# A change to a kernel

A Trainium2 kernel in Tile for eight cores. Each change is traced through the code before it is run; then its result is given, and at the end why.

## The inputs

From the reference program:

~~~python
D_MODEL = 1024
BATCH = 1
SEQ = 2048
DEPTH = 1
DEC_BATCH = 1
DEC_SEQ = 512
PAST_LEN = 128
N_META = 16
EPS = 1e-6
CONV_WIDTH = 3 * D_MODEL // 8
CONV_HEADS = 6
POOL_GROUPS = 4
POOL_WINDOWS = (2, 4, 8, 16)
POOL_WIDTH = 3 * D_MODEL // 8
POOL_GROUP_DIM = POOL_WIDTH // POOL_GROUPS
FOURIER_HEADS = 4
FOURIER_WIDTH = D_MODEL - CONV_WIDTH - POOL_WIDTH
FOURIER_HEAD_DIM = FOURIER_WIDTH // FOURIER_HEADS
MIX_WIDTH = CONV_WIDTH + POOL_WIDTH + FOURIER_WIDTH
IN_WIDTH = 3 * CONV_WIDTH + POOL_WIDTH + FOURIER_WIDTH
D_FF = -(-8 * D_MODEL // (3 * 256)) * 256
kernel_name = "hymba_conv_pool_fourier_encoder"
_drawn_inputs = setup_float32
def setup_float32(seed: int = 0) -> dict:
    key = jax.random.key(0)
    ks = jax.random.split(key, 16)
    f32 = jnp.float32
    nrm = lambda k, shape, s: jax.random.normal(k, shape, f32) * s
    return {
        "x_prompt": nrm(ks[0], (BATCH, SEQ, D_MODEL), 1.0),
        "x_sample": nrm(ks[1], (DEC_BATCH, DEC_SEQ, D_MODEL), 1.0),
        "meta_tokens": nrm(ks[2], (N_META, D_MODEL), 1.0),
        "norm1_g": 1.0 + nrm(ks[3], (DEPTH, D_MODEL), 0.02),
        "w_in": nrm(ks[4], (DEPTH, D_MODEL, IN_WIDTH), D_MODEL ** -0.5),
        "conv_w": nrm(ks[5], (DEPTH, 3, CONV_WIDTH), 3 ** -0.5),
        "pool_w": nrm(ks[6], (DEPTH, POOL_GROUPS, POOL_GROUP_DIM, POOL_GROUP_DIM), POOL_GROUP_DIM ** -0.5),
        "pool_scale": 1.0 + nrm(ks[7], (DEPTH, POOL_WIDTH), 0.1),
        "mix_g": 1.0 + nrm(ks[8], (DEPTH, MIX_WIDTH), 0.02),
        "w_out": nrm(ks[9], (DEPTH, MIX_WIDTH, D_MODEL), MIX_WIDTH ** -0.5),
        "norm2_g": 1.0 + nrm(ks[10], (DEPTH, D_MODEL), 0.02),
        "w_gate_up": nrm(ks[11], (DEPTH, D_MODEL, 2 * D_FF), D_MODEL ** -0.5),
        "w_down": nrm(ks[12], (DEPTH, D_FF, D_MODEL), D_FF ** -0.5),
        "final_g": 1.0 + nrm(ks[13], (D_MODEL,), 0.02),
    }
def setup_float32(seed=0):
    import zlib
    import numpy as np
    out = dict(_drawn_inputs(seed))
    spreads = {}
    factors = {'norm1_g': 2.941, 'mix_g': 3.879, 'norm2_g': 5.215, 'final_g': 2.739}
    for name, (base, spread) in spreads.items():
        noise = np.random.default_rng([zlib.crc32(name.encode()), seed]).standard_normal(out[name].shape)
        drawn = base * np.exp(spread * noise) if base else spread * noise
        out[name] = __import__('jax').numpy.asarray(drawn.astype(out[name].dtype))
    for name, factor in factors.items():
        out[name] = (out[name] * factor).astype(out[name].dtype)
    return out
def setup_inputs():
    return {k: jnp.asarray(v).astype(jnp.bfloat16) for k, v in setup_float32(0).items()}
~~~

## The kernel

This version passes the check below. Parts that the changes do not touch are left out, as marked.

~~~python
from contextlib import ExitStack
import ml_dtypes
import numpy as np
import concourse.bass as bass
from concourse import mybir
from concourse.libnrt import (
    TRN2_NUM_CORES_PER_NODE,
    PhysicalAddress,
    get_dma_mask_from_physical,
    logical_to_physical_core_id,
)
BF = mybir.dt.bfloat16
F32 = mybir.dt.float32
ACTF = mybir.ActivationFunctionType
ALU = mybir.AluOpType
D = 1024
LP, LS = 2064, 528
NP_, NS = 128, 32
# ... lines 19 to 24 stand in the diff
NDFF = 2816
# ... lines 26 to 73 stand in the diff
        return np.cos(ang) / np.sqrt(length), np.sin(ang) / np.sqrt(length)
    for r in range(8):
        k = NP_ * r + 1 + np.arange(KP)
        ks = NS * r + 1 + np.arange(KS)
        for s in range(8):
            c, q = cs(NP_ * s + 1 + np.arange(128), k, LP)
# ... lines 80 to 92 stand in the diff
def _head_tables():
    a = np.arange(64)
    ang = 2 * np.pi * ((a[:, None] * a[None, :]) % 64) / 64
    out = np.zeros((128, 3, 128))
    for h in range(2):
        s = slice(64 * h, 64 * h + 64)
        out[s, 0, s] = np.cos(ang) / 8
# ... lines 100 to 106 stand in the diff
    out = np.zeros((8, 128, 4, NB), np.float64)
    for r in range(8):
# ... lines 109 to 119 stand in the diff
            dst[j] = (0, NP_ * r + 16 + j)
            dst[NG + j] = (1, LP - 1 - NP_ * r - j)
        for j in range(NS):
            dst[NP_ + j] = (2, NS * r + 16 + j)
            dst[NG + NP_ + j] = (3, LS - 1 - NS * r - j)
        for g, win in enumerate((2, 4, 8, 16)):
            left, right = win // 2, win - 1 - win // 2
            full = np.zeros((K_IN + 384, NT))
            for o, (seg, n) in dst.items():
                last = (LP if seg < 2 else LS) - 1
                lo, hi = max(n - left, 0), min(n + right, last)
                for m in range(lo, hi + 1):
                    full[where[(seg, m)], o] = 1.0 / (hi - lo + 1)
                full[where[(seg, n)], o] -= 1.0
            assert not full[:K_IN].any()
            full = full[K_IN:]
            c = 0
            used = np.zeros_like(full)
            for q, o0, w in BANDS:
                out[r, :, g, c:c + w] = full[128 * q:128 * q + 128, o0:o0 + w]
                used[128 * q:128 * q + 128, o0:o0 + w] = 1
                c += w
            assert not (full * (1 - used)).any()
    return out
# ... lines 144 to 150 stand in the diff
    return np.concatenate(parts, axis=2).astype(ml_dtypes.bfloat16)
TS0 = 8 * 2 * KP
T00 = TS0 + 8 * 2 * KS
HD0 = T00 + 2 * KN
BD0 = HD0 + 384
TABW = BD0 + 4 * NB
NODE = TRN2_NUM_CORES_PER_NODE
POOL_PIECES = ((0, 0, 0, 96, 0), (1, 1, 0, 32, 96), (2, 1, 32, 64, 0), (3, 2, 0, 64, 64), (4, 2, 64, 32, 0), (5, 3, 0, 96, 32))
def kernel(tc, ins, outs):
    nc = tc.nc
    sync, gp, dve, act, pe = nc.sync, nc.gpsimd, nc.vector, nc.scalar, nc.tensor
    groups = [list(range(8))]
    x, xs = ins["x_prompt"][0], ins["x_sample"][0]
    meta = ins["meta_tokens"]
    w_in, w_out = ins["w_in"][0], ins["w_out"][0]
    w_gu, w_dn = ins["w_gate_up"][0], ins["w_down"][0]
    c_perm = nc.inline_tensor(_static_perm(), name="c_perm")
    c_edge = nc.inline_tensor(_edge_perm(), name="c_edge")
    c_tab = nc.inline_tensor(_mixer_tables(), name="c_tab")
    with ExitStack() as top:
        per = top.enter_context(tc.sbuf_pool(name="per", bufs=1))
        gup = top.enter_context(tc.sbuf_pool(name="gup", bufs=5))
        psp = top.enter_context(tc.psum_pool(name="psp", bufs=8))
        def ps_tile():
            return psp.tile([128, 512], F32, name="ps")
        early = ExitStack()
# ... lines 177 to 200 stand in the diff
        def rows(src, v, lo, hi, n):
# ... lines 202 to 231 stand in the diff
        tab = ea.tile([128, TABW], BF, name="tab")
# ... lines 233 to 252 stand in the diff
        g1 = per.tile([128, 8], F32, name="g1")
        dve.tensor_copy(g1[:], g1ps[:, 0:8])
        def spread():
# ... lines 256 to 274 stand in the diff
            return pairview(t, A_O, S_O, NP_, NS, 0)
        tps = []
# ... lines 277 to 283 stand in the diff
                    pe.matmul(tp[:, c0:c0 + w], T[i][0:n, 128 * k:128 * k + 128], p, start=(q == 0), stop=(q == len(moves) - 1))
        head = [ps_tile() for _ in range(4)]
        for part in ((0,), (1,)):
            for k in range(4):
                transpose(head[k], k, part)
        for k in range(8):
# ... lines 290 to 299 stand in the diff
            if k == 3:
                hl = e1.tile([128, 4, 2], BF, name="hl")
                hlb = e1.tile([128, 4, 2, 128], BF, name="hlb")
                gp.tensor_copy(hl[:, :, 0], ms[:])
                gp.tensor_tensor(hl[:, :, 1], ms[:], hl[:, :, 0], op=ALU.subtract)
                gp.tensor_copy(hlb[:], hl[:].unsqueeze(3).to_broadcast([128, 4, 2, 128]))
        for k in (4, 5, 6, 7):
            xf_main(k)
        rps = ps_tile()
# ... lines 309 to 322 stand in the diff
        act.copy(gcol[:], gps[:, 0:36])
        gmix, g2, gfin, pscale, cw = gcol[:, 0:8], gcol[:, 8:16], gcol[:, 16:24], gcol[:, 24:27], gcol[:, 27:36]
        def cin(t):
            return pairview(t, A_O, S_O, NP_ + 2, NS + 2, 1)
        def cpk(t):
            v = t[:, 0:328].rearrange("p (g c) -> p g c", g=2)
            return v[:, :, 0:130], v[:, :, 130:164]
        Ro = ea.tile([128, NT], F32, name="Ro")
        for o, i in zip(outview(Ro), inview(R)):
            gp.tensor_copy(o, i)
        Rc2 = ea.tile([128, 328], F32, name="Rc2")
        for o, i in zip(cpk(Rc2), cin(R)):
            dve.tensor_tensor(o, i, i, op=ALU.mult)
        s1.close()
        e2 = early.enter_context(tc.sbuf_pool(name="e2", bufs=2, reuse_waits="tile"))
        mixin = ea.tile([128, 8, NT], F32, name="mixin")
        def conv_mm(ps, w, t):
            (om, os_) = cpk(ps)
            for k in range(8):
                im, is_ = cin(xg[:, k])
                wk_ = w[:, k, 128 * t:128 * t + 128]
                pe.matmul(om, wk_, im, start=(k == 0), stop=False)
                pe.matmul(os_, wk_, is_, start=False, stop=(k == 7))
        ys = []
        for k in range(8):
            for o, i in zip(outview(xo[:, k]), inview(xT[:, k])):
                gp.tensor_copy(o, i)
        pxas = {}
        def conv_xa(t):
            pxas[t] = ps_tile()
            conv_mm(pxas[t], w_xa, t)
        def conv_tile(t):
            conv_xa(t)
            conv_rest(t)
        def conv_rest(t):
            pxa = pxas[t]
            v = e2.tile([128, 332], F32, name="v")
            dve.tensor_tensor(v[:, 0:328], pxa[:, 0:328], Rc2[:], op=ALU.mult)
            pgc = ps_tile()
            conv_mm(pgc, w_gc, t)
            dve.tensor_tensor(v[:, 0:328], pgc[:, 0:328], v[:, 0:328], op=ALU.mult)
            y = e2.tile([128, 2, 162], F32, name="y")
            act.activation(y[:], v[:, 0:328].rearrange("p (g c) -> p g c", g=2)[:, :, 1:163], ACTF.Copy, scale=cw[:, 3 + t:4 + t])
            pl = v[:].rearrange("p (g c) -> p g c", g=2)[:, :, 0:162]
            pr = v[:, 2:326].rearrange("p (g c) -> p g c", g=2)
            dve.scalar_tensor_tensor(y[:], pl, cw[:, t:t + 1], y[:], op0=ALU.mult, op1=ALU.add)
            dve.scalar_tensor_tensor(y[:], pr, cw[:, 6 + t:7 + t], y[:], op0=ALU.mult, op1=ALU.add)
            yr = ea.tile([128, NT], F32, name=f"yr{t}")
            om, os_ = outview(yr)
            rm, rs = outview(Ro)
            gp.tensor_tensor(om, y[:, :, 0:NP_], rm, op=ALU.mult)
            gp.tensor_tensor(os_, y[:, :, 130:162], rs, op=ALU.mult)
            ys.append(yr)
        conv_xa(0)
        rtps = ps_tile()
        TOK = ((0, 128), (B_O, 128), (F_IN, 96), (K_IN, 128), (K_IN + 128, 128), (K_IN + 256, 128))
        for q, (c0, w) in enumerate(TOK):
            for h in range(2):
                pe.matmul(rtps[0:w, q:q + 1], Rp[:, h, c0:c0 + w], ones[0:1, 0:1], start=(q + h == 0), stop=(q + h == 6))
        rt = ea.tile([128, 7], F32, name="rt")
        dve.tensor_copy(rt[:, 0:2], rtps[:, 0:2])
        dve.tensor_copy(rt[0:96, 2:3], rtps[0:96, 2:3])
        dve.tensor_copy(rt[:, 3:6], rtps[:, 3:6])
        dve.tensor_scalar(rt[:, 6:7], rt[:, 1:2], -1.0, None, op0=ALU.mult)
        pay = ea.tile([128, 768], BF, name="pay")
        dve.memset(pay[96:128, 512:768], 0.0)
        xa_s = ea.tile([128, 256], F32, name="xa_s")
        act.activation(xa_s[:], xab[:, 0:256], ACTF.Copy, scale=rt[:, 0:1])
        dve.scalar_tensor_tensor(pay[:, 0:256], xab[:, 256:512], rt[:, 1:2], xa_s[:], op0=ALU.mult, op1=ALU.add)
        act.activation(pay[0:96, 512:768], xd[0:96, 0:256], ACTF.Copy, scale=rt[0:96, 2:3])
        dve.scalar_tensor_tensor(pay[:, 256:512], xab[:, 256:512], rt[:, 6:7], xa_s[:], op0=ALU.mult, op1=ALU.add)
        rec = ea.tile([128, 8, 768], BF, name="rec")
        with tc.collective(replica_groups=groups, shared_outs=[rec[:]], sems=1) as cc:
# ... lines 396 to 402 stand in the diff
        for h in range(2):
            sync.dma_start(out=wout[:, :, 512 * h:512 * h + 512], in_=wo_src[:, :, 512 * h:512 * h + 512])
        gu_src = w_gu.rearrange("(k p) c -> p k c", p=128)
        gut = []
        def load_gu(i):
            t = gup.tile([128, 8, 512], BF, name="gu")
            if i < 5:
                dve.tensor_copy(t[0:1, 0, 0:512:256], pay[0:1, 0:2])
            sync.dma_start(out=t[:, :, 0:256], in_=gu_src[:, :, 256 * i:256 * i + 256])
            sync.dma_start(out=t[:, :, 256:512], in_=gu_src[:, :, NDFF + 256 * i:NDFF + 256 * i + 256])
            gut.append(t)
        for i in range(5):
            load_gu(i)
        conv_rest(0)
        xp = ea.tile([128, 3, 384], BF, name="xp")
# ... lines 418 to 424 stand in the diff
        dd = ea.tile([96, 4, NT], BF, name="dd")
        for g in range(4):
            ps = ps_tile()
            c = BD0 + g * NB
            for q, (k0, o0, w) in enumerate(BANDS):
                pe.matmul(ps[0:96, o0:o0 + w], xp[:, k0, 96 * g:96 * g + 96], tab[:, c:c + w],
                          start=(q == 0), stop=(q == len(BANDS) - 1))
                c += w
            (act.copy if g % 2 else dve.tensor_copy)(dd[:, g], ps[0:96, 0:NT])
        mixb = ea.tile([128, 8, NT], BF, name="mixb")
        def square(t):
            sqm = e2.tile([128, NT], F32, name="sqm", bufs=3)
            act.activation(sqm[:], mixin[:, t], ACTF.Square)
            return sqm
        def total(eng, sq):
            for s in sq[1:-1]:
                eng.tensor_tensor(sq[0][:], sq[0][:], s[:], op=ALU.add)
            out = e2.tile([128, NT], BF, name="sqt")
            eng.tensor_tensor(out[:], sq[0][:], sq[-1][:], op=ALU.add)
            return out
        def branch_norm(lo, hi, sqt, width):
            ps = ps_tile()
            pe.matmul(ps[:, 0:NT], ones[:, 0:128], sqt[:], start=True, stop=True)
            rr = ea.tile([128, NT], F32, name=f"rr{lo}")
            rstd(rr[:], ps[:, 0:NT], 1.0 / width)
            for t in range(lo, hi):
                dve.scalar_tensor_tensor(mixb[:, t], mixin[:, t], gmix[:, t:t + 1], rr[:], op0=ALU.mult, op1=ALU.mult)
        psq = []
        for j in range(3):
            ps = ps_tile()
            for h in range(2):
                q = 2 * j + h
                pe.matmul(ps[:, 0:NT], pw[:, q, :], dd[:, POOL_PIECES[q][1], :], start=(h == 0), stop=(h == 1))
            act.activation(mixin[:, 3 + j], ps[:, 0:NT], ACTF.Copy, scale=pscale[:, j:j + 1])
            psq.append(square(3 + j))
        def gate_b(t):
            ps = ps_tile()
            om, os_ = outview(ps)
            for k in range(8):
                im, is_ = inview(xg[:, k])
                w = w_gb[:, k, 128 * t:128 * t + 128]
                pe.matmul(om, w, im, start=(k == 0), stop=False)
                pe.matmul(os_, w, is_, start=False, stop=(k == 7))
            dve.tensor_tensor(mixin[:, t], ps[:, 0:NT], ys[t][:], op=ALU.mult)
        gate_b(0)
# ... lines 470 to 476 stand in the diff
            f0 = 128 * ft
            pe.matmul(ps[:, 0:2 * KN], rec[0:96, 0, 512 + f0:512 + f0 + 128], tab[0:96, T00:HD0], start=True, stop=False)
            for s in range(8):
                pe.matmul(ps[:, 0:KP], rec[:, s, f0:f0 + 128], tmv[:, s, 0:KP], start=False, stop=False)
# ... lines 481 to 487 stand in the diff
        gate_b(1)
        fsq = []
        for ft in range(2):
            ps = ps_tile()
            for q, c0 in ((0, 0), (1, KN)):
                for o0, w, cin0, tab_i in ((0, NP_, 15, (0, 2)), (NP_, NS, KP + 15, (0, 2)),
                                           (NG, NP_, 0, (0, 1)), (NG + NP_, NS, KP, (0, 1))):
                    pe.matmul(ps[:, o0:o0 + w], hv[:, tab_i[q], :], csd[:, ft, c0 + cin0:c0 + cin0 + w],
                              start=(q == 0 and o0 == 0), stop=(q == 1 and o0 == NG + NP_))
            act.copy(mixin[:, 6 + ft], ps[:, 0:NT])
            fsq.append(square(6 + ft))
        gate_b(2)
        fsq = total(dve, fsq)
        asq = total(dve, [square(t) for t in range(3)])
        h2 = per.tile([128, 8, NT], F32, name="h2")
        hg = per.tile([128, 8, NT], BF, name="hg")
        sq2 = per.tile([128, 4, NT], F32, name="sq2")
        wk2 = early.enter_context(tc.sbuf_pool(name="wk2", bufs=2))
        sq2b = per.tile([128, NT], BF, name="sq2b")
        pss = {j: ps_tile() for j in range(6)}
        def wo_mm(j, part):
            for k in part:
                pe.matmul(pss[j][:, 0:NT], wout[:, k, 128 * j:128 * j + 128], mixb[:, k], start=(k == 3), stop=(k == 2))
        def finish_h2(j):
            dve.tensor_tensor(h2[:, j], pss[j][:, 0:NT], xo[:, j], op=ALU.add)
            act.activation(hg[:, j], h2[:, j], ACTF.Copy, scale=g2[:, j:j + 1])
        def sq_h2(j):
            if j < 4:
                act.activation(sq2[:, j], h2[:, j], ACTF.Square)
            else:
                t = wk2.tile([128, NT], F32, name="sqj")
                act.activation(t[:], h2[:, j], ACTF.Square)
                dve.tensor_tensor(sq2[:, j - 4], sq2[:, j - 4], t[:], op=ALU.add)
            if j == 5:
                dve.tensor_tensor(sq2[:, 0], sq2[:, 0], sq2[:, 1], op=ALU.add)
            if j == 7:
                dve.tensor_tensor(sq2[:, 2], sq2[:, 2], sq2[:, 3], op=ALU.add)
                dve.tensor_tensor(sq2b[:], sq2[:, 0], sq2[:, 2], op=ALU.add)
        for j in range(6):
            wo_mm(j, (3, 4, 5))
            if j == 0:
                branch_norm(6, 8, fsq, 256)
            if j == 4:
                branch_norm(0, 3, asq, 384)
        for j in range(6):
            wo_mm(j, (6, 7))
        for j in range(6):
            wo_mm(j, (0, 1, 2))
            finish_h2(j)
        for j in range(3):
            sq_h2(j)
        for j in (6, 7):
            pss[j] = ps_tile()
            wo_mm(j, (3, 4, 5, 6, 7, 0, 1, 2))
            finish_h2(j)
            sq_h2(j - 3)
        for j in (5, 6, 7):
            sq_h2(j)
        early.close()
        late = top.enter_context(tc.sbuf_pool(name="late", bufs=1, reuse_waits="tile"))
        wk = top.enter_context(tc.sbuf_pool(name="wk", bufs=3, reuse_waits="tile"))
        wdn = late.tile([128, NF, D], BF, name="wdn")
        wd_src = w_dn.rearrange("(k p) c -> p k c", p=128)
        def load_dn(a, b):
            sync.dma_start(out=wdn[:, a:b, :], in_=wd_src[:, a:b, :])
        for i in range(5, NF // 2):
            load_dn(4 * (i - 5), min(4 * (i - 4), NF))
            load_gu(i)
        r2 = late.tile([128, NT], F32, name="r2")
        def norm2():
            ps = ps_tile()
            pe.matmul(ps[:, 0:NT], ones[:, 0:128], sq2b[:], start=True, stop=True)
            rstd(r2[:], ps[:, 0:NT], 1.0 / D)
        actT = late.tile([128, NF, NT], BF, name="actT")
        def swiglu(f, pg, pu):
            gs = wk.tile([128, NT], F32, name="gs")
            dve.tensor_tensor(gs[:], pg[:, 0:NT], r2[:], op=ALU.mult)
            sg = wk.tile([128, NT], BF, name="sg")
            act.activation(sg[:], gs[:], ACTF.Silu)
            us = wk.tile([128, NT], BF, name="us")
            dve.tensor_tensor(us[:], pu[:, 0:NT], r2[:], op=ALU.mult)
            dve.tensor_tensor(actT[:, f], sg[:], us[:], op=ALU.mult)
# ... lines 570 to 584 left out
        def ch(t, ci):
            if ci < 2:
                return t[:, NG * ci:NG * ci + 128]
            return t.rearrange("p (g c) -> p g c", g=2)[:, :, 128:NG]
        orecs = [late.tile([128, 8, D], BF, name=f"orec_{ci}") for ci in range(3)]
        with tc.collective(replica_groups=groups, shared_outs=[o[:, 1:8, :] for o in orecs], sems=10) as cc:
            for ci, n in enumerate((128, 128, 64)):
                h3 = late.tile([128, 8, 128], BF, name=f"h3_{ci}")
                sq3 = late.tile([128, 8, 128], BF, name=f"sq3_{ci}")
                for j in range(8):
                    ps = ps_tile()
                    acc_out = ps[:, 0:n]
# ... lines 597 to 601 left out
                    if ci == 0:
                        dve.tensor_tensor(h3f[:, 0:n], ps[:, 0:n], h2[:, j, 0:128], op=ALU.add)
                    elif ci == 1:
                        dve.tensor_tensor(h3f[:, 0:n][:, ::-1], ps[:, 0:n], h2[:, j, NG:NG + 128], op=ALU.add)
                    else:
                        dve.tensor_tensor(h3f[:, 0:32], ps[:, 0:32], h2[:, j, 128:NG], op=ALU.add)
                        dve.tensor_tensor(h3f[:, 32:64][:, ::-1], ps[:, 32:64], h2[:, j, NG + 128:NT], op=ALU.add)
                    act.activation(sq3[:, j, :n], h3f[:, :n], ACTF.Square)
                    dve.tensor_scalar(h3[:, j, :n], h3f[:, :n], gfin[:, j:j + 1], None, op0=ALU.mult)
# ... lines 611 to 614 left out
                rstd(rr[0:n], rp[0:n, 0:1], 1.0 / D)
                ob = orecs[ci][:, 0, :]
                tp = [ps_tile(), ps_tile()]
                for j in range(8):
                    pe.matmul(tp[j // 4][0:n, 128 * (j % 4):128 * (j % 4) + 128], h3[:, j, :n], idt, start=True, stop=True)
                act.activation(ob[0:n, 0:512], tp[0][0:n, :], ACTF.Copy, scale=rr[0:n])
                dve.tensor_scalar(ob[0:n, 512:1024], tp[1][0:n, :], rr[0:n], None, op0=ALU.mult)
                cuts, s0 = (((0, 64, 128), 0), ((0, 32, 64, 96, 128), 2), ((0, 16, 32, 48, 64), 6))[ci]
                to_root(tc, cc, cc.sems[s0:], orecs[ci], cuts)
                emit_out(nc, outs, orecs[ci], ci, pid == 0)
def to_root(tc, cc, sems, orec, cuts):
    n = cuts[-1]
    pieces = [(sems[i], cuts[i], cuts[i + 1]) for i in range(len(cuts) - 1)]
    for arm in tc.SwitchCoreId([mybir.EngineType.Pool], n=NODE):
        rank = arm.logical % 8
        root = logical_to_physical_core_id(arm.logical - rank, arm.node_id_4, trn_type="TRN2")
        if rank:
            pa = PhysicalAddress.from_phys(root, node_id=arm.node_id_4)
            for sem, p0, p1 in pieces:
                cc.remote_dma(orec[p0:p1, rank, :], orec[p0:p1, 0, :], remote_sem=sem, pid=pa.pnc, routing_id=pa.rid,
                              dma_engine_mask=get_dma_mask_from_physical(arm.pa.phys, root))
        else:
            total = 0
            for r in range(1, 8):
                src = logical_to_physical_core_id(arm.logical + r, arm.node_id_4, trn_type="TRN2")
                total += bin(get_dma_mask_from_physical(src, root)).count("1")
            cc.wait_entry_barrier(synchronizes=[orec[0:n, 1:8, :]])
            for sem, p0, p1 in pieces:
                cc.wait_inc(sem, total, acquire=[orec[p0:p1, 1:8, :]])
def emit_out(nc, outs, orec, ci, root):
# ... lines 645 to 648 left out
    if ci == 0:
        rows = o0[0:1024, :].rearrange("(r p) d -> p r d", p=128)
        for p in (0, 64):
            store(sync, rows[p:p + 64], orec[p:p + 64])
    elif ci == 1:
        rows = o0[1024:2048, :].rearrange("(r p) d -> p r d", p=128)
        for p in (0, 32, 64, 96):
            store(sync, rows[p:p + 32], orec[p:p + 32, ::-1, :])
# ... lines 657 to 663 left out
~~~

## The check

Each version is built for the chip and then run in the instruction-level simulator with its race detector on. The run must end, and the outputs must be finite and agree with the reference within bounds. A version can fail by a data race, a semaphore race, a deadlock, NaN or inf, wrong values, a read of memory that it has not written, or a refusal by the build. The simulator fills memory that was never written with NaN and refuses most reads of bytes that still belong to an earlier tile. Tile gives a tile its slot at its first write; tiles of one tag take their slots in the order in which the code first writes them, while other ready work may be reordered; a deadlock over slots is found when the kernel is built. The race detector takes semaphore waits and drains, with what follows from them, as order. Queue order serves between TensorE's matmuls and transposes, except in the row-tile case below; on another engine it does not order a compute instruction's write after an earlier compute instruction's read, whatever the distance. It also counts as data races, when nothing orders them, two engines on one PSUM bank and 32-partition quadrant, reads included; two matmuls from different row tiles of one tiling mode into one bank and quadrant; and two Pool instructions in which different Q7 cores both read or both write the same 16 partitions, the cores being counted from each operand's start partition. A wait on an engine's compute instruction covers its earlier compute instructions. Most reads of SBUF or PSUM bytes last written under another tensor's name are refused, padding included.

## Change 1, to the kernel above

~~~diff
--- before.py
+++ after.py
@@ -19,6 +19,7 @@
 KP, KS = 143, 47
 KN = KP + KS
 XW = 484
+XC = 488
 NT = 2 * (NP_ + NS)
 NG = NP_ + NS
 EPS = 1e-6
@@ -26,48 +27,48 @@
 NF = NDFF // 128
 def input_shard_spec():
     return {}
-A_IN, B_IN, S_IN, U_IN, F_IN = 0, 150, 293, 340, 387
-A_O, B_O, S_O, U_O = 15, 157, 301, 347
+A_IN, S_IN, U_IN, B_IN, F_IN = 0, 150, 197, 244, 387
+A_O, S_O, U_O, B_O = 15, 158, 204, 251
 LEFT = [1025 + i for i in range(15)]
 LEFT_S = [257 + i for i in range(15)]
+SA_R, SB_R, AR_R, M2_R, N2 = 0, 54, 101, 108, 123
+AL_R, BU_R, BL_R, M3_R, LP_R, LS_R, N3 = 0, 15, 22, 30, 46, 61, 76
+T2_OUT = ((0, 143, 101), (101, 419, 65))
+T3_OUT = ((166, 0, 15), (181, 244, 7), (188, 379, 40))
+EW = 228
 def _static_perm():
     ident = np.eye(128)
-    p2 = np.zeros((128, 7 + 8 + 39 + 40 + 82))
-    for m in range(7):
-        p2[79 + m, m] = 1
-    for m in range(8):
-        p2[93 - m, 7 + m] = 1
-    for m in range(39):
-        p2[m, 15 + m] = 1
-    for m in range(40):
-        p2[78 - m, 54 + m] = 1
-    for m in range(17):
-        p2[m, 94 + m] = 1
-    for m in range(32):
-        p2[78 - m, 94 + 17 + m] = 1
-    for m in range(31):
-        p2[94 + m, 94 + 49 + m] = 1
-    return np.concatenate([ident, ident[::-1], p2], axis=1).astype(ml_dtypes.bfloat16)
-PI, PJ, P2 = 0, 128, 256
-PW = 256 + 176
-T2_OUT = ((0, 143, 7), (7, 285, 8), (15, 301, 39), (54, 347, 40), (94, 402, 82))
-T3_OUT = ((0, 0, 15), (15, 150, 7), (22, 293, 8), (30, 340, 7), (37, 387, 15))
+    return np.concatenate([ident, ident[::-1]], axis=1).astype(ml_dtypes.bfloat16)
 def _edge_perm():
-    out = np.zeros((8, 59, 52), np.float32)
+    out = np.zeros((8, 128, EW), np.float32)
     for r in range(8):
-        for m in range(15):
-            out[r, m if r else 44 + m, m] = 1
-            out[r, 15 + m if r else 44 + m, 37 + m] = 1
-        for m in range(8):
-            out[r, 22 + m if r else 51 + m, 22 + m] = 1
-        for m in range(7):
+        def s_up(n):
+            i = n - 1 - NS * r
             if r:
-                out[r, 36 - m, 15 + m] = 1
-                out[r, 43 - m, 30 + m] = 1
+                return SA_R + i
+            return SA_R + n - 16 if n >= 16 else M2_R + n - 1
+        def s_down(n):
+            base = 472 - NS * r if r else 465
+            return SB_R + n - 16 - base if n < LS else None
+        def a_left(n):
+            return AL_R + n - 1 - NP_ * r if r else M3_R + n
+        cols2 = [AR_R + m for m in range(7)]
+        cols2 += [s_up(8 + NS * r + c) for c in range(47)]
+        cols2 += [s_down(534 - NS * r - c) for c in range(47)]
+        cols2 += [s_up(1 + NS * r + m) for m in range(32)]
+        cols2 += [s_down(527 - NS * r - m) for m in range(32)] + [None]
+        cols3 = [a_left(1 + NP_ * r + m) for m in range(15)]
+        cols3 += [BU_R + 6 - m if r else None for m in range(7)]
+        cols3 += [BL_R + 7 - m for m in range(8)]
+        cols3 += [LP_R + m for m in range(15)] + [LS_R + m for m in range(15)] + [M3_R, None]
+        for c, row in enumerate(cols2 + cols3):
+            if row is not None:
+                out[r, row, c] = 1
     return out.astype(ml_dtypes.bfloat16)
+PI, PJ = 0, 128
 def _dft_tables():
     tm = np.zeros((8, 128, 8, 2 * KP), np.float64)
-    ts = np.zeros((8, 64, 8, 2 * KS), np.float64)
+    ts = np.zeros((8, 96, 8, 2 * KS), np.float64)
     t0 = np.zeros((8, 128, 2 * KN), np.float64)
     def cs(n, kk, length):
         ang = 2 * np.pi * ((n[:, None] * kk[None, :]) % length) / length
@@ -80,13 +81,13 @@
             tm[r, :, s, :KP], tm[r, :, s, KP:] = c, q
             n = NS * s + 1 + np.arange(32)
             c, q = cs(np.concatenate([n, LS - n]), ks, LS)
-            ts[r, :, s, :KS], ts[r, :, s, KS:] = c, q
-        t0[r, :64, KP:KN] = ts[r, :, 0, :KS]
-        t0[r, :64, KN + KP:] = ts[r, :, 0, KS:]
-        rows = 64 + np.array(list(range(15)) + [30])
+            ts[r, 32:, s, :KS], ts[r, 32:, s, KS:] = c, q
+        t0[r, :96, KP:KN] = ts[r, :, 0, :KS]
+        t0[r, :96, KN + KP:] = ts[r, :, 0, KS:]
+        rows = np.array(list(range(15)) + [30])
         c, q = cs(np.array(LEFT + [0]), k, LP)
         t0[r, rows, :KP], t0[r, rows, KN:KN + KP] = c, q
-        rows = 64 + np.array(list(range(15, 30)) + [30])
+        rows = np.array(list(range(15, 30)) + [30])
         c, q = cs(np.array(LEFT_S + [0]), ks, LS)
         t0[r, rows, KP:KN], t0[r, rows, KN + KP:] = c, q
     return tm, ts, t0
@@ -100,7 +101,7 @@
         out[s, 1, s] = np.sin(ang) / 8
         out[s, 2, s] = -np.sin(ang) / 8
     return out.astype(ml_dtypes.bfloat16)
-BANDS = ((0, 0, 128), (1, 113, 15), (1, NG, NG), (2, NP_, NS), (2, NG + 98, 62))
+BANDS = ((0, 0, 128), (1, 113, 15), (1, 128, 32), (2, 160, 128), (1, 160, 19), (1, 288, 32))
 NB = sum(w for _, _, w in BANDS)
 K_IN = 7
 def _band_tables():
@@ -109,11 +110,11 @@
         where = {}
         for c in range(A_IN, B_IN):
             where[(0, 1 + NP_ * r + c - A_IN)] = c
-        for c in range(B_IN, S_IN):
+        for c in range(B_IN, F_IN):
             where[(1, 2070 - NP_ * r - (c - B_IN))] = c
         for c in range(S_IN, U_IN):
             where[(2, 8 + NS * r + c - S_IN)] = c
-        for c in range(U_IN, F_IN):
+        for c in range(U_IN, B_IN):
             where[(3, 534 - NS * r - (c - U_IN))] = c
         dst = {}
         for j in range(NP_):
@@ -144,7 +145,7 @@
 def _mixer_tables():
     tm, ts, t0 = _dft_tables()
     tsf = np.zeros((8, 128, 8 * 2 * KS), np.float32)
-    tsf[:, :64] = ts.reshape(8, 64, -1)
+    tsf[:, :96] = ts.reshape(8, 96, -1)
     hd = np.broadcast_to(_head_tables().astype(np.float32).reshape(1, 128, 384), (8, 128, 384))
     parts = [tm.astype(np.float32).reshape(8, 128, -1), tsf, t0.astype(np.float32), hd,
              _band_tables().reshape(8, 128, -1)]
@@ -177,24 +178,23 @@
         ea = early.enter_context(tc.sbuf_pool(name="early", bufs=1))
         s1 = ExitStack()
         e1 = s1.enter_context(tc.sbuf_pool(name="e1", bufs=1))
-        perm = per.tile([128, PW], BF, name="perm")
+        perm = per.tile([128, 256], BF, name="perm")
         idt = perm[:, PI:PI + 128]
-        edge = e1.tile([59, 52], BF, name="edge")
+        edge = e1.tile([128, EW], BF, name="edge")
         T = [e1.tile([128, D], BF, name=f"T{i}") for i in range(4)]
         g1row = e1.tile([8, 128], BF, name="g1row")
         gains = e1.tile([36, 128], BF, name="gains")
+        pid = nc.partition_id()
         sync.dma_start(out=perm[:], in_=c_perm[:, :])
-        gp.dma_start(out=T[2][94:109, :], in_=x[1009:1024, :])
-        gp.dma_start(out=T[2][109:124, :], in_=xs[241:256, :])
-        gp.dma_start(out=T[2][124:125, :], in_=meta[0:1, :])
-        gp.dma_start(out=T[3][44:59, :], in_=meta[1:16, :])
-        act.dma_start(out=g1row[:], in_=ins["norm1_g"][0].rearrange("(j p) -> j p", p=128))
+        gp.dma_start(out=T[2][M2_R:N2, :], in_=meta[1:16, :])
+        gp.dma_start(out=T[3][M3_R:LP_R, :], in_=meta[0:16, :])
+        gp.dma_start(out=T[3][LP_R:LS_R, :], in_=x[1009:1024, :])
+        gp.dma_start(out=T[3][LS_R:N3, :], in_=xs[241:256, :])
         ones = per.tile([128, 512], BF, name="ones")
         dve.memset(ones[:], 1.0)
         warm = ps_tile()
         for _ in range(12):
             pe.matmul(warm[:], ones[:, 0:128], ones[:], start=True, stop=True)
-        pid = nc.partition_id()
         first = pid > 0
         def off(v, lo, hi):
             return nc.s_assert_within(v, lo, hi, skip_runtime_bounds_check_because="the core index is 0..7, which gives exactly this range")
@@ -202,30 +202,25 @@
             return src[bass.ds(off(v, lo, hi), n), :]
         sync.dma_start(out=T[0][:], in_=rows(x, pid * 128, 0, 896, 128))
         act.dma_start(out=T[1][:], in_=rows(x, 1920 - pid * 128, 1024, 1920, 128))
-        sync.dma_start(out=T[2][0:39, :], in_=rows(xs, pid * 32, 0, 224, 39))
-        act.dma_start(out=T[2][39:79, :], in_=rows(xs, 472 - pid * 32, 248, 472, 40))
-        sync.dma_start(out=T[3][0:15, :], in_=rows(x, pid * 128 - first * 15, 0, 881, 15))
-        act.dma_start(out=T[3][15:30, :], in_=rows(xs, pid * 32 - first * 15, 0, 209, 15))
-        sync.dma_start(out=T[2][79:86, :], in_=rows(x, pid * 128 + 128, 128, 1024, 7))
-        act.dma_start(out=T[2][86:94, :], in_=rows(x, 1912 - pid * 128, 1016, 1912, 8))
+        sync.dma_start(out=T[2][SA_R:SB_R, :], in_=rows(xs, pid * 32 - first * 15, 0, 209, 54))
+        act.dma_start(out=T[2][SB_R:AR_R, :], in_=rows(xs, 465 + first * 7 - pid * 32, 248, 465, 47))
+        sync.dma_start(out=T[2][AR_R:M2_R, :], in_=rows(x, pid * 128 + 128, 128, 1024, 7))
+        act.dma_start(out=T[3][BL_R:M3_R, :], in_=rows(x, 1912 - pid * 128, 1016, 1912, 8))
+        sync.dma_start(out=T[3][AL_R:BU_R, :], in_=rows(x, pid * 128 - first * 15, 0, 881, 15))
         gp.dma_start(out=edge[:], in_=c_edge[bass.ds(pid, 1), :, :].rearrange("o p c -> (o p) c"))
-        gp.dma_start(out=T[3][30:37, :], in_=rows(x, 2041 + first * 7 - pid * 128, 1152, 2041, 7))
-        gp.dma_start(out=T[3][37:44, :], in_=rows(xs, 505 + first * 7 - pid * 32, 288, 505, 7))
+        gp.dma_start(out=T[3][BU_R:BL_R, :], in_=rows(x, 2041 + first * 7 - pid * 128, 1152, 2041, 7))
+        act.dma_start(out=g1row[:], in_=ins["norm1_g"][0].rearrange("(j p) -> j p", p=128))
+        win_src = w_in.rearrange("(k p) c -> p k c", p=128)
+        win = ea.tile([128, 8, 1408], BF, name="win")
+        dve.tensor_copy(win[0:1, 0, 0:1408:352], T[0][0:1, 0:4])
+        w_f, w_xa, w_gc, w_p = win[:, :, 0:256], win[:, :, 256:640], win[:, :, 640:1024], win[:, :, 1024:1408]
+        for t, c in ((w_f, 1536), (w_xa, 0), (w_gc, 768)):
+            sync.dma_start(out=t, in_=win_src[:, :, c:c + t.shape[2]])
         for row, n, src in ((0, 8, ins["mix_g"][0]), (8, 8, ins["norm2_g"][0]),
                             (16, 8, ins["final_g"]), (24, 3, ins["pool_scale"][0])):
-            gp.dma_start(out=gains[row:row + n, :], in_=src.rearrange("(j p) -> j p", p=128))
-        gp.dma_start(out=gains[27:36, :], in_=ins["conv_w"][0].rearrange("t (j p) -> (t j) p", p=128))
-        win_src = w_in.rearrange("(k p) c -> p k c", p=128)
-        def load_win(name, lo, hi, after=None):
-            t = ea.tile([128, 8, hi - lo], BF, name=name)
-            if after is not None:
-                dve.tensor_copy(t[0:1, 0, 0:2], after[0:1, 0:2])
-            sync.dma_start(out=t[:], in_=win_src[:, :, lo:hi])
-            return t
-        w_f = load_win("w_f", 1536, 1792, g1row)
-        w_xa = load_win("w_xa", 0, 384, T[0])
-        w_gc = load_win("w_gc", 768, 1152, T[0])
-        w_p = load_win("w_p", 1152, 1536, T[0])
+            sync.dma_start(out=gains[row:row + n, :], in_=src.rearrange("(j p) -> j p", p=128))
+        sync.dma_start(out=gains[27:36, :], in_=ins["conv_w"][0].rearrange("t (j p) -> (t j) p", p=128))
+        sync.dma_start(out=w_p, in_=win_src[:, :, 1152:1536])
         epst = per.tile([128, 1], F32, name="epst")
         dve.memset(epst[:], EPS)
         act.preload_act_table_set("abs_reciprocal_sqrt_and_small")
@@ -233,20 +228,19 @@
         gp.dma_start(out=tab[:], in_=c_tab[bass.ds(pid, 1), :, :].rearrange("o p c -> (o p) c"))
         pw = ea.tile([96, 6, 128], BF, name="pw")
         dve.memset(pw[:], 0.0)
-        for q, g, c, n, o in POOL_PIECES:
-            dve.tensor_copy(pw[0:1, q, o:o + 2], T[0][0:1, 0:2])
+        dve.tensor_copy(pw[0:1].rearrange("p (a b) c -> p a (b c)", b=2)[:, :, 0:256:240], T[0][0:1, 0:6].rearrange("p (a b) -> p a b", b=2))
         for q, g, c, n, o in POOL_PIECES:
             sync.dma_start(out=pw[:, q, o:o + n], in_=ins["pool_w"][0][g, :, c:c + n])
         def rstd(out, mean_sq, scale):
             n = out.shape[0]
             act.activation(out, mean_sq, ACTF.Abs_reciprocal_sqrt, bias=epst[0:n], scale=scale)
-        nrow = (128, 128, 125, 59)
+        nrow = (128, 128, N2, N3)
         ms = e1.tile([128, 4], F32, name="ms")
         dve.memset(ms[:], 0.0)
         junk = e1.tile([128, D], BF, name="junk")
         junk2 = e1.tile([128, D], BF, name="junk2")
         dve.tensor_tensor_reduce(junk2[:], T[0][:], T[0][:], 1.0 / D, 0.0, ALU.mult, ALU.add, ms[:, 0:1])
-        for i in (3, 1, 2):
+        for i in (1, 3, 2):
             act.activation(junk[:nrow[i], :], T[i][:nrow[i], :], ACTF.Square, scale=1.0 / 32, accum_out=ms[:nrow[i], i:i + 1])
         g1ps = ps_tile()
         pe.matmul(g1ps[:, 0:8], g1row[:], idt[0:8, 0:8], start=True, stop=True)
@@ -256,19 +250,19 @@
             yield 0, 128, perm[:, PI:PI + 128], A_O, 128
             yield 1, 128, perm[:, PJ:PJ + 128], B_O, 128
             for p0, c0, w in T2_OUT:
-                yield 2, 125, perm[0:125, P2 + p0:P2 + p0 + w], c0, w
+                yield 2, N2, edge[0:N2, p0:p0 + w], c0, w
             for p0, c0, w in T3_OUT:
-                yield 3, 59, edge[:, p0:p0 + w], c0, w
+                yield 3, N3, edge[0:N3, p0:p0 + w], c0, w
         moves = list(spread())
-        xT = ea.tile([128, 8, XW], BF, name="xT")
-        xg = ea.tile([128, 8, XW], BF, name="xg")
+        xT = ea.tile([128, 8, XC], BF, name="xT")
+        xg = ea.tile([128, 8, XC], BF, name="xg")
         xo = per.tile([128, 8, NT], BF, name="xo")
         def outview(t, c0=0):
             return (t[:, c0:c0 + NT].rearrange("p (g c) -> p g c", g=2)[:, :, 0:NP_],
                     t[:, c0:c0 + NT].rearrange("p (g c) -> p g c", g=2)[:, :, NP_:NG])
         def pairview(t, c_main, c_side, main, side, lead):
             m0, s0 = c_main - lead, c_side - lead
-            m = t[:, m0:m0 + 284].rearrange("p (g c) -> p g c", g=2)[:, :, 0:main]
+            m = t[:, m0:m0 + 472].rearrange("p (g c) -> p g c", g=2)[:, :, 0:main]
             s = t[:, s0:s0 + 92].rearrange("p (g c) -> p g c", g=2)[:, :, 0:side]
             return m, s
         def inview(t):
@@ -277,7 +271,7 @@
         xab = ps_tile()
         def xf_main(k):
             for c0, o in ((0, 0), (B_O, 256)):
-                pe.matmul(xab[:, o:o + 256], xg[:, k, c0:c0 + 128], w_f[:, k, :], start=(k == 0 and o == 0), stop=(k == 7 and o == 256))
+                pe.matmul(xab[:, o:o + 256], xg[:, k, c0:c0 + 128], w_f[:, k], start=(k == 0 and o == 0), stop=(k == 7 and o == 256))
         def transpose(tp, k, part):
             for q, (i, n, p, c0, w) in enumerate(moves):
                 if i in part:
@@ -290,10 +284,10 @@
             tp = head[k] if k < 4 else ps_tile()
             transpose(tp, k, (2, 3) if k < 4 else (0, 1, 2, 3))
             if k in (1, 3, 5, 7):
-                act.copy(xT[:, k, :], tp[:, 0:XW])
+                act.copy(xT[:, k, 0:XW], tp[:, 0:XW])
             else:
-                dve.tensor_copy(xT[:, k, :], tp[:, 0:XW])
-            dve.tensor_scalar(xg[:, k, :], xT[:, k, :], g1[:, k:k + 1], None, op0=ALU.mult)
+                dve.tensor_copy(xT[:, k, 0:XW], tp[:, 0:XW])
+            dve.tensor_scalar(xg[:, k, 0:XW], xT[:, k, 0:XW], g1[:, k:k + 1], None, op0=ALU.mult)
             tps.append(tp)
             if k >= 4:
                 xf_main(k - 4)
@@ -309,14 +303,14 @@
         for q, (i, n, p, c0, w) in enumerate(moves):
             for h in range(2):
                 pe.matmul(rps[:, c0:c0 + w], hlb[0:n, i, h, :], p, start=(q + h == 0), stop=(q == len(moves) - 1 and h == 1))
-        R = ea.tile([128, XW], F32, name="R")
-        rstd(R[:], rps[:, 0:XW], 1.0)
+        R = ea.tile([128, XC], F32, name="R")
+        rstd(R[:, 0:XW], rps[:, 0:XW], 1.0)
         Rp = ea.tile([1, 2, XW], BF, name="Rp")
-        dve.tensor_copy(Rp[:, 0], R[0:1, :])
-        dve.tensor_tensor(Rp[:, 1], R[0:1, :], Rp[:, 0], op=ALU.subtract)
+        dve.tensor_copy(Rp[:, 0], R[0:1, 0:XW])
+        dve.tensor_tensor(Rp[:, 1], R[0:1, 0:XW], Rp[:, 0], op=ALU.subtract)
         xd = ps_tile()
         for k in range(8):
-            pe.matmul(xd[0:96, 0:256], xg[:, k, F_IN:F_IN + 96], w_f[:, k, :], start=(k == 0), stop=(k == 7))
+            pe.matmul(xd[0:96, 0:256], xg[:, k, F_IN:F_IN + 96], w_f[:, k], start=(k == 0), stop=(k == 7))
         gps = ps_tile()
         pe.matmul(gps[:, 0:36], gains[:], idt[0:36, 0:36], start=True, stop=True)
         gcol = per.tile([128, 36], F32, name="gcol")
@@ -396,7 +390,9 @@
             (sem,) = cc.sems
             inc = cc.remote_dma_broadcast_einops(rec[:], pay[:], remote_sem=sem, repeat="R p f -> S p R f")
             cc.wait_inc(sem, inc, acquire=[rec[:]])
-        w_gb = load_win("w_gb", 384, 768, pay)
+        w_gb = ea.tile([128, 8, 384], BF, name="w_gb")
+        dve.tensor_copy(w_gb[0:1, 0, 0:2], pay[0:1, 0:2])
+        sync.dma_start(out=w_gb[:], in_=win_src[:, :, 384:768])
         wout = ea.tile([128, 8, D], BF, name="wout")
         dve.tensor_copy(wout[0:1, 0, 0:1024:512], pay[0:1, 0:2])
         wo_src = w_out.rearrange("(k p) c -> p k c", p=128)
@@ -418,7 +414,7 @@
         for q in range(3):
             ps = ps_tile()
             for k in range(8):
-                pe.matmul(ps[:, 0:384], xg[:, k, K_IN + 128 * q:K_IN + 128 * q + 128], w_p[:, k, :], start=(k == 0), stop=(k == 7))
+                pe.matmul(ps[:, 0:384], xg[:, k, K_IN + 128 * q:K_IN + 128 * q + 128], w_p[:, k], start=(k == 0), stop=(k == 7))
             act.activation(xp[:, q], ps[:, 0:384], ACTF.Copy, scale=rt[:, 3 + q:4 + q])
         conv_tile(1)
         conv_tile(2)
@@ -470,7 +466,7 @@
         psq = total(gp, psq)
         csd = ea.tile([128, 2, 2 * KN], BF, name="csd")
         tmv = tab[:, 0:TS0].rearrange("p (s c) -> p s c", s=8)
-        tsv = tab[0:64, TS0:T00].rearrange("p (s c) -> p s c", s=8)
+        tsv = tab[0:96, TS0:T00].rearrange("p (s c) -> p s c", s=8)
         hv = tab[:, HD0:BD0].rearrange("p (s c) -> p s c", s=3)
         for ft in range(2):
             ps = ps_tile()
@@ -481,7 +477,7 @@
                 pe.matmul(ps[:, KN:KN + KP], rec[:, s, 256 + f0:256 + f0 + 128], tmv[:, s, KP:], start=False, stop=False)
             sv = ps[:, 0:2 * KN].rearrange("p (g c) -> p g c", g=2)[:, :, KP:KN]
             for s in range(1, 8):
-                pe.matmul(sv, rec[0:64, s, 512 + f0:512 + f0 + 128],
+                pe.matmul(sv, rec[0:96, s, 512 + f0:512 + f0 + 128],
                           tsv[:, s, :].rearrange("p (g c) -> p g c", g=2), start=False, stop=(s == 7))
             (act.copy if ft else dve.tensor_copy)(csd[:, ft], ps[:, 0:2 * KN])
         branch_norm(3, 6, psq, 384)
~~~

### Trace

1. Hunks in the diff's order.
 - `XC = 488` is new.
 - The column layout of `xT`/`xg`/`R` becomes A 0, S 150, U 197, B 244, F 387. Row maps for T[2] (123 rows) and T[3] (76) appear, with `EW = 228`.
 - `_static_perm` shrinks to 256 columns, and `_edge_perm` becomes 8×128×228.
 - The DFT table `ts` goes to 96 rows, `BANDS` has six entries, and the `where` ranges follow the layout.
 - `perm`, `edge` and the T[2]/T[3] loads change. One `win` tile replaces `w_f`, `w_xa`, `w_gc`, `w_p`.
 - The `gains` loads move to sync, and one strided copy gates `pw`.
 - `nrow`, `spread`, `pairview` (472) and the `0:XW` slices change. `w_gb` keeps its own tile, and `tsv`/`rec` use 96 rows.

2. Does `spread` fill all 484 columns once? T[0] gives 15..142 and T[1] gives 251..378. T[2] gives 143..243 (101) and 419..483 (65). T[3] gives 0..14, 244..250 and 379..418 (40). No gap and no overlap. `cols2` has 7+47+47+32+32+1 = 166 entries and `cols3` has 15+7+8+15+15+2 = 62, total 228 = EW. The offsets 166, 181, 188 match 166, +15, +7.

3. Are all T rows written before they are read? T[2]: 0–53, 54–100, 101–107, 108–122, so N2 = 123. T[3]: 0–14, 15–21, 22–29, 30–45, 46–60, 61–75, so N3 = 76. `nrow` uses these counts, and the matmuls read `edge[0:N2]` and `edge[0:N3]` of a tile whose DMA fills all 128 rows. No unwritten row is read.

4. Dynamic row offsets. `pid * 32 - first * 15`: 0 at r=0, 17 at r=1, 209 at r=7, matching (0, 209). `465 + first * 7 - pid * 32`: 465 at r=0 (ends at 512), 440 at r=1, 248 at r=7. The AR load at r=7 starts at 1024. The BU load starts at 2041 at r=0 (ends at 2048) and 1152 at r=7. All stay inside their tensors.

5. Does the selection pick the right tokens? For r=1, S columns are n = 40..86. T[2] row 0 holds xs[17], which is n=33, and `i = n-1-32` runs 7..53, correct. For r=0, row 0 holds n=16; n=8..15 use `M2_R + n - 1` = 115..122, and row 108 is meta[1], so these agree.
 `s_down` at r=1: n = 502..456 gives 54+46 down to 54+0. At r=0, n=534..528 are None, 527 gives row 100 and 488 gives row 61. At r=7 the base is 248; n=310 gives offset 46 and 264 gives 0.
 B edges: column 244+m needs x[2054-128r-m]; row `BU_R+6-m` holds x[2048-128r+6-m], equal. Column 379+m needs x[1919-128r-m]; `BL_R+7-m` holds x[1912-128r+7-m], equal. A left at r=0: n=1..15 go to rows 31..45, which are meta[1..15].

6. Columns with None (418, 483, and the r=0 overhangs) have `rps` = 0. `rstd` then gives about 1/sqrt(1e-6) = 1000, finite, and xg there is zero, so products are 0. No NaN arises.

7. `pairview`: main starts at 15, and 472/2 = 236 puts group 1 at 251 = B_O. Side starts at 158 with half 46, so group 1 is 204 = U_O. The slice ends at 487, within 488, and this is what XC serves. With lead 1 the views are 14..143, 250..379, 157..190, 203..236. Columns 484..487 are never written; are they read? The last column taken is 379, so no. `cin(R)` and `inview(R)` have the same bounds.

8. Fourier rows. F columns 387..482: 0–14 are x[1009..1023] (n=1025..1039), 15–29 are xs[241..255] (n=257..271), 30 is meta 0, 31 is zero, 32–63 are n=1+32r+m, 64–95 are 527-32r-m. `ts[r, 32:, ...]` holds `[n, LS - n]`, the same order, and rows 0–31 stay zero. `t0` rows 0–14 plus 30 and 15–29 plus 30 match.
 For s=1..7, `rec[0:96, s, ...]` multiplies rows 0–31 by zeros. These are finite, since `pay[0:96, 512:768]` is written by the activation. `tsf[:, :96]` matches `tab[0:96, ...]`, so shapes and K agree.

9. Bands. Pool inputs are cut at 7, 135, 263 and 391.
 - A output j reads columns 7+j..22+j, so chunk 0 serves all 128 and chunk 1 serves j≥113, which is (1,113,15).
 - S reads 150..196 and U 197..243, both in chunk 1.
 - B reads 244+j..259+j: chunk 1 for j≤18, which is (1,160,19), and chunk 2 at most 386.
 The asserts hold, and nothing falls below column 7. Accumulation: only the first matmul starts. The Trainium skill's PSUM page says a start clears the whole bank's written bits over the quadrants, after which each element overwrites first and then adds. (1,113,15) and (1,160,19) land on already written columns and add, and the others overwrite. NB = 354 on both sides of `c += w`.

10. `win`: the gating copy writes columns 0, 352, 704, 1056, one inside each of 0–255, 256–639, 640–1023, 1024–1407. Each is covered by a later DMA over the same bytes, and Tile orders write after write. Source columns 1536, 0, 768, 1152 are those of the removed loads. `w_f[:, k]` is [128, 256], and `w[:, k, 128*t:...]` works on the views. The removed `g1row` copy took only a delay of `w_f` with it.

11. `pw` copy: the merged view is [1, 3, 256], and `0:256:240` gives 0 and 240, which is column 0 of even q and column 112 of odd q. Are these overwritten? Even pieces start at o=0. Odd pieces cover 96–127, 64–127 and 32–127, all including 112. The step does not divide 256; ordinary slicing counts two, matching the [1, 3, 2] source. Whether the builder rounds otherwise is not visible, and numpy-like indexing speaks for two.

12. `gains` rows 0–35 are all written, now from sync. The sync queue waits for T[0] through the `win` copy, and T[0] is issued earlier on that queue, so no cycle forms. Operands of the new matmuls start at partition 0, so no second row tile appears in a bank. Space: `perm` loses 352 bytes a partition and `edge` gains 352. `xT`/`xg` gain 128 and `R` 16, while `tab` loses 344; `win` equals the four old tiles. Total use falls. PSUM tags and counts are unchanged.

13. Weighing: no fault was found. The riskiest access is the wider `pairview` slice to column 487, closed by `XC = 488` and the inner `0:main` cut. Next is the non-dividing step in the `pw` copy. The forecast is that the version passes.

Verdict before the run: it passes the check (chance of passing: 88 in 100).

### Result

The version passed the check.

## Why change 1 passed

A near version read memory that it had not written, or went out of bounds:

~~~text
concourse.bass_interp.WorkerFailure: Worker process crashed during simulation: 1 (exit code 1), 2 (exit code 1), 3 (exit code 1), 4 (exit code 1), 5 (exit code 1), 6 (exit code 1), 7 (exit code 1), 8 (exit code 1)
Worker 1 raised RuntimeError: Attempt to read data for psum tensor ps_195 (id: 4) accessed memory that's partially uninitialized
(The other workers' errors are in this exception's `raised`, and on stderr.)
~~~

From that version to this one:

~~~diff
--- before.py
+++ after.py
@@ -34,7 +34,7 @@
 SA_R, SB_R, AR_R, M2_R, N2 = 0, 54, 101, 108, 123
 AL_R, BU_R, BL_R, M3_R, LP_R, LS_R, N3 = 0, 15, 22, 30, 46, 61, 76
-T2_OUT = ((0, 143, 101), (101, 419, 64))
-T3_OUT = ((165, 0, 15), (180, 244, 7), (187, 379, 40))
-EW = 227
+T2_OUT = ((0, 143, 101), (101, 419, 65))
+T3_OUT = ((166, 0, 15), (181, 244, 7), (188, 379, 40))
+EW = 228
 def _static_perm():
     ident = np.eye(128)
@@ -57,5 +57,5 @@
         cols2 += [s_down(534 - NS * r - c) for c in range(47)]
         cols2 += [s_up(1 + NS * r + m) for m in range(32)]
-        cols2 += [s_down(527 - NS * r - m) for m in range(32)]
+        cols2 += [s_down(527 - NS * r - m) for m in range(32)] + [None]
         cols3 = [a_left(1 + NP_ * r + m) for m in range(15)]
         cols3 += [BU_R + 6 - m if r else None for m in range(7)]
~~~

The place most easily broken is the PSUM column coverage of the transposes. `transpose` and the `rps` matmuls fill a bank only where a move in `spread` writes, yet the evacuations read the whole range: `tp[:, 0:XW]` and `rps[:, 0:XW]` with `XW = 484`.

In this version T[2] gives 143..243 and 419..483, through `(101, 419, 65)`. T[0], T[1] and T[3] give 15..142, 251..378, 0..14, 244..250 and 379..418, so all 484 columns are written. The `[None]` at the end of `cols2` supplies the all-zero selector column for 483, and the T[3] offsets move to 166, 181 and 188.

In the near version the move was `(101, 419, 64)`, ending at 482. Column 483 was then never written by a matmul, and the simulator refused the read: "accessed memory that's partially uninitialized". The message names only `ps_195`, so it does not show which of these tiles was read, a `tp` tile or `rps`; both lack the same column.

The deciding rule, that a read of unwritten PSUM is refused, comes from the check and the message. The PSUM page says data persists there, so on a chip that column would hold old values; no printed view takes column 483 for a result (not run).

The trace in hindsight. Step 2 decided it: it lists the move ranges, finds "No gap and no overlap", and counts 166 + 62 = 228 selector columns, which is exactly what the near version missed.

Step 6's list of None columns holds: 418 is F column 31 and 483 is the added padding column. The overhangs occur at r=0 alone, in 197..203 and 244..250; at r=7 BU is filled and `s_down(534 - 224 - c)` starts at 310. 

The pass settles the doubt of step 11 over the step 240 in the `pw` copy: the build accepted two columns.

To carry over. When a relayout changes which matmuls fill a PSUM tile, add up the written column ranges against every full-width read, padding columns included, since a padding column still needs a writer.
